# A change to a kernel

A Trainium2 kernel in Tile. Each change is traced through the code before it is run; then its result is given, and at the end why.

## The reference

~~~python
import math
import jax, jax.numpy as jnp
from jax import lax
import numpy as np
D_MODEL = 1024
BATCH = 1
SEQ = 1024
DEPTH = 1
ATTN_WIDTH = D_MODEL // 2
SSM_WIDTH = D_MODEL - ATTN_WIDTH
HEAD_DIM = 64
N_Q_HEADS = ATTN_WIDTH // HEAD_DIM
N_KV_HEADS = 2
Q_PER_KV = N_Q_HEADS // N_KV_HEADS
KV_WIDTH = N_KV_HEADS * HEAD_DIM
WINDOW = 128
BLOCK = 128
SSM_GROUP = 16
N_SSM_GROUPS = SSM_WIDTH // SSM_GROUP
STATE = 64
D_FF = 4 * D_MODEL
IN_WIDTH = ATTN_WIDTH + 2 * KV_WIDTH + SSM_WIDTH
N_MOD = 6
EPS = 1e-6
NEG_INF = -1e30
DT_MIN = 1e-3
DT_MAX = 1e-1
kernel_name = "hymba_swa_s5_sqrelu_adaln"
def rmsnorm(x, g):
    xf = x.astype(jnp.float32)
    y = xf * lax.rsqrt(jnp.mean(xf * xf, axis=-1, keepdims=True) + EPS)
    return (y * g.astype(jnp.float32)).astype(x.dtype)
def alibi_slopes():
    s = 2.0 ** (-8.0 * np.arange(1, N_Q_HEADS + 1) / N_Q_HEADS)
    return jnp.asarray(s, dtype=jnp.float32).reshape(N_KV_HEADS, Q_PER_KV)
def sliding_window_attention(q, k, v, sinks):
    b, l = q.shape[0], q.shape[1]
    nb = l // BLOCK
    qb = q.reshape(b, nb, BLOCK, N_KV_HEADS, Q_PER_KV, HEAD_DIM)
    def band(t):
        t = t.reshape(b, l, N_KV_HEADS, HEAD_DIM)
        tp = jnp.pad(t, ((0, 0), (BLOCK, 0), (0, 0), (0, 0)))
        tb = tp.reshape(b, nb + 1, BLOCK, N_KV_HEADS, HEAD_DIM)
        return jnp.concatenate([tb[:, :-1], tb[:, 1:]], axis=2)
    kb, vb = band(k), band(v)
    scores = jnp.einsum('bnqhgd,bnshd->bnhgqs', qb, kb).astype(jnp.float32) * (HEAD_DIM ** -0.5)
    r = jnp.arange(BLOCK)[:, None]
    j = jnp.arange(2 * BLOCK)[None, :]
    diff = BLOCK + r - j
    key_pos = (jnp.arange(nb)[:, None, None] - 1) * BLOCK + j[None]
    valid = ((diff >= 0) & (diff < WINDOW))[None] & (key_pos >= 0)
    bias = -alibi_slopes()[:, :, None, None] * diff.astype(jnp.float32)
    scores = jnp.where(valid[None, :, None, None], scores + bias, NEG_INF)
    sink = jnp.broadcast_to(sinks.astype(jnp.float32).reshape(1, 1, N_KV_HEADS, Q_PER_KV, 1, 1),
                            scores.shape[:-1] + (1,))
    probs = jax.nn.softmax(jnp.concatenate([scores, sink], axis=-1), axis=-1)[..., :-1]
    out = jnp.einsum('bnhgqs,bnshd->bnqhgd', probs.astype(v.dtype), vb)
    return out.reshape(b, l, ATTN_WIDTH)
def s5_mixer(u, lam_re, lam_im, log_dt, b_re, b_im, c_re, c_im, d_skip, w_glu, b_glu):
    bsz, l = u.shape[0], u.shape[1]
    uf = u.astype(jnp.float32)
    ug = uf.reshape(bsz, l, N_SSM_GROUPS, SSM_GROUP)
    dt = jnp.exp(log_dt.astype(jnp.float32))[:, None]
    lr = lam_re.astype(jnp.float32)
    li = lam_im.astype(jnp.float32)
    mag = jnp.exp(lr * dt)
    ang = li * dt
    ab_r = mag * jnp.cos(ang)
    ab_i = mag * jnp.sin(ang)
    nr = ab_r - 1.0
    ni = ab_i
    den = lr * lr + li * li
    f_r = (nr * lr + ni * li) / den
    f_i = (ni * lr - nr * li) / den
    br = b_re.astype(jnp.float32)
    bi = b_im.astype(jnp.float32)
    bb_r = f_r[..., None] * br - f_i[..., None] * bi
    bb_i = f_r[..., None] * bi + f_i[..., None] * br
    bu_r = jnp.einsum('blgc,gpc->blgp', ug, bb_r)
    bu_i = jnp.einsum('blgc,gpc->blgp', ug, bb_i)
    a_r = jnp.broadcast_to(ab_r, bu_r.shape)
    a_i = jnp.broadcast_to(ab_i, bu_i.shape)
    def combine(e1, e2):
        a1r, a1i, b1r, b1i = e1
        a2r, a2i, b2r, b2i = e2
        return (a2r * a1r - a2i * a1i,
                a2r * a1i + a2i * a1r,
                a2r * b1r - a2i * b1i + b2r,
                a2r * b1i + a2i * b1r + b2i)
    _, _, h_r, h_i = lax.associative_scan(combine, (a_r, a_i, bu_r, bu_i), axis=1)
    y = (jnp.einsum('blgp,gcp->blgc', h_r, c_re.astype(jnp.float32))
         - jnp.einsum('blgp,gcp->blgc', h_i, c_im.astype(jnp.float32)))
    y = y.reshape(bsz, l, SSM_WIDTH) + d_skip.astype(jnp.float32) * uf
    z = jax.nn.gelu(y).astype(u.dtype)
    return z * jax.nn.sigmoid(z @ w_glu + b_glu)
def setup_inputs(seed: int = 0) -> dict:
    key = jax.random.key(seed)
    ks = jax.random.split(key, 32)
    f32 = jnp.float32
    def nrm(k, shape, scale):
        return jax.random.normal(k, shape, f32) * scale
    def gain(k, shape):
        return 1.0 + 0.05 * jax.random.normal(k, shape, f32)
    L, G, P, C = DEPTH, N_SSM_GROUPS, STATE, SSM_GROUP
    n_idx = jnp.arange(P, dtype=f32)[None, None, :]
    return {
        "x": nrm(ks[0], (BATCH, SEQ, D_MODEL), 1.0),
        "c": nrm(ks[1], (BATCH, D_MODEL), 1.0),
        "w_ada": nrm(ks[2], (L, D_MODEL, N_MOD * D_MODEL), 0.5 * D_MODEL ** -0.5),
        "b_ada": nrm(ks[3], (L, N_MOD * D_MODEL), 0.02),
        "pre_mix_g": gain(ks[4], (L, D_MODEL)),
        "w_in": nrm(ks[5], (L, D_MODEL, IN_WIDTH), D_MODEL ** -0.5),
        "attn_sinks": nrm(ks[6], (L, N_Q_HEADS), 0.5),
        "lam_re": -0.5 * jnp.exp(0.05 * jax.random.normal(ks[7], (L, G, P), f32)),
        "lam_im": math.pi * n_idx + 0.01 * jax.random.normal(ks[8], (L, G, P), f32),
        "log_dt": jax.random.uniform(ks[9], (L, G), f32, math.log(DT_MIN), math.log(DT_MAX)),
        "b_re": nrm(ks[10], (L, G, P, C), (2.0 * C) ** -0.5),
        "b_im": nrm(ks[11], (L, G, P, C), (2.0 * C) ** -0.5),
        "c_re": nrm(ks[12], (L, G, C, P), (2.0 * P) ** -0.5 * 4.0),
        "c_im": nrm(ks[13], (L, G, C, P), (2.0 * P) ** -0.5 * 4.0),
        "d_skip": nrm(ks[14], (L, SSM_WIDTH), 1.0),
        "w_glu": nrm(ks[15], (L, SSM_WIDTH, SSM_WIDTH), SSM_WIDTH ** -0.5),
        "b_glu": nrm(ks[16], (L, SSM_WIDTH), 0.02),
        "attn_out_g": gain(ks[17], (L, ATTN_WIDTH)),
        "ssm_out_g": gain(ks[18], (L, SSM_WIDTH)),
        "w_out": nrm(ks[19], (L, D_MODEL, D_MODEL), D_MODEL ** -0.5),
        "post_mix_g": gain(ks[20], (L, D_MODEL)),
        "pre_mlp_g": gain(ks[21], (L, D_MODEL)),
        "w_mlp_in": nrm(ks[22], (L, D_MODEL, D_FF), D_MODEL ** -0.5),
        "w_mlp_out": nrm(ks[23], (L, D_FF, D_MODEL), D_FF ** -0.5),
        "post_mlp_g": gain(ks[24], (L, D_MODEL)),
    }
def reference(x, c, w_ada, b_ada, pre_mix_g, w_in, attn_sinks, lam_re, lam_im, log_dt,
              b_re, b_im, c_re, c_im, d_skip, w_glu, b_glu, attn_out_g, ssm_out_g, w_out,
              post_mix_g, pre_mlp_g, w_mlp_in, w_mlp_out, post_mlp_g):
    c_act = jax.nn.silu(c)
    split_pts = [ATTN_WIDTH, ATTN_WIDTH + KV_WIDTH, ATTN_WIDTH + 2 * KV_WIDTH]
    for i in range(DEPTH):
        mod = c_act @ w_ada[i] + b_ada[i]
        sh1, sc1, g1, sh2, sc2, g2 = [m[:, None, :] for m in jnp.split(mod, N_MOD, axis=-1)]
        h = rmsnorm(x, pre_mix_g[i]) * (1.0 + sc1) + sh1
        proj = h @ w_in[i]
        q, k, v, u = jnp.split(proj, split_pts, axis=-1)
        attn = sliding_window_attention(q, k, v, attn_sinks[i])
        ssm = s5_mixer(u, lam_re[i], lam_im[i], log_dt[i], b_re[i], b_im[i], c_re[i], c_im[i],
                       d_skip[i], w_glu[i], b_glu[i])
        heads = jnp.concatenate([rmsnorm(attn, attn_out_g[i]), rmsnorm(ssm, ssm_out_g[i])], axis=-1)
        mixed = heads @ w_out[i]
        x = x + g1 * rmsnorm(mixed, post_mix_g[i])
        h = rmsnorm(x, pre_mlp_g[i]) * (1.0 + sc2) + sh2
        f = jnp.square(jax.nn.relu(h @ w_mlp_in[i])) @ w_mlp_out[i]
        x = x + g2 * rmsnorm(f, post_mlp_g[i])
    return x
_drawn_inputs = setup_inputs
def setup_inputs(seed=0):
    import zlib
    import numpy as np
    out = dict(_drawn_inputs(seed))
    spreads = {}
    factors = {'pre_mix_g': 3.466,
     'attn_sinks': 3.321,
     'lam_re': 8.0,
     'b_glu': 8.0,
     'attn_out_g': 5.806,
     'ssm_out_g': 5.423,
     'post_mix_g': 3.548,
     'pre_mlp_g': 3.499,
     'post_mlp_g': 4.282}
    for name, (base, spread) in spreads.items():
        noise = np.random.default_rng([zlib.crc32(name.encode()), seed]).standard_normal(out[name].shape)
        drawn = base * np.exp(spread * noise) if base else spread * noise
        out[name] = __import__('jax').numpy.asarray(drawn.astype(out[name].dtype))
    for name, factor in factors.items():
        out[name] = (out[name] * factor).astype(out[name].dtype)
    return out
~~~

## The kernel

This version passes the check below. Parts that the changes do not touch are left out, as marked.

~~~python
import math
from contextlib import ExitStack
import concourse.bass as bass
import concourse.tile as tile
from concourse import mybir
from concourse._compat import with_exitstack
from concourse.masks import make_identity
F32 = mybir.dt.float32
F32R = mybir.dt.float32r
BF16 = mybir.dt.bfloat16
AF = mybir.ActivationFunctionType
ALU = mybir.AluOpType
AX = mybir.AxisListType
P = 128
D = 1024
S = 1024
NT = 8
KC = 8
FF = 4096
NF = FF // P
G = 32
CI = 16
NST = 64
W = 512
EPS = 1e-6
BIG = 1e31
SLOPES = [2.0 ** (-(h + 1)) for h in range(8)]
@with_exitstack
def tile_hymba(ctx: ExitStack, tc: tile.TileContext, x, c, w_ada, b_ada, pre_mix_g, w_in,
               attn_sinks, lam_re, lam_im, log_dt, b_re, b_im, c_re, c_im, d_skip, w_glu,
               b_glu, attn_out_g, ssm_out_g, w_out, post_mix_g, pre_mlp_g, w_mlp_in,
               w_mlp_out, post_mlp_g, out, dbg=None):
    nc = tc.nc
    V, A, PL, T, SY = nc.vector, nc.scalar, nc.gpsimd, nc.tensor, nc.sync
    x = x[0].rearrange("(c j) d -> j c d", j=NT)
    out = out[0].rearrange("(c j) d -> j c d", j=NT)
    w_ada, w_in, w_glu, w_out = w_ada[0], w_in[0], w_glu[0], w_out[0]
# ... lines 38 to 46 left out
    def ct(shape, dt, name):
        return cp.tile(shape, dt, tag=name, name=nm(name))
    def slot(tag, shape, dt, name):
        return sp.tile(shape, dt, tag=tag, name=nm(name))
    NBANK = {"A": 4, "B": 2, "C": 1, "D": 1}
    def ps(tag, name="ps"):
        return pp.tile([P, 512], F32, tag=tag, name=nm(name), bufs=NBANK[tag])
    rot = [0]
    def psR(tags, name="pr"):
        rot[0] += 1
        return ps(tags[rot[0] % len(tags)], name)
    def mark(name):
        if dbg is not None and "_marks" in dbg:
            dbg["_marks"].append((name, nc.cur_bb.bb.instructions[-1].name))
# ... lines 61 to 65 left out
    def f32(ap):
        return ap.bitcast(F32)
    def mm3(ps, lh, ll, rh, rl, first, last):
        T.matmul(ps, lh, rh, start=first, stop=False)
        T.matmul(ps, lh, rl, start=False, stop=False)
        T.matmul(ps, ll, rh, start=False, stop=last)
    def tt(e, o, a, b, op):
        e.tensor_tensor(o, a, b, op=op)
    MUL, ADD, SUB = ALU.mult, ALU.add, ALU.subtract
    vrow = slot("G2S", [P, 2, P], F32, "vrow")
    A.dma_start(vrow[0:8, 0], c.rearrange("o (r f) -> (o r) f", f=P))
    A.dma_start(vrow[8:56, 0], b_ada.rearrange("o (r f) -> (o r) f", f=P))
    A.dma_start(vrow[56:64, 0], pre_mix_g.rearrange("o (r f) -> (o r) f", f=P))
    prm = slot("S7", [G, 16, NST], F32, "prm")
    lam = prm[:, 0:2]
    ldt = ct([G, 1], F32, "ldt")
    PL.dma_start(ldt, log_dt.rearrange("o g -> g o"))
    PL.dma_start(lam[:, 0], lam_re[0])
    PL.dma_start(lam[:, 1], lam_im[0])
    dsk = ct([G, CI], F32, "dsk")
    snk = ct([P, 8], F32, "snk")
    def small_loads():
        A.dma_start(vrow[0:8, 1], pre_mlp_g.rearrange("o (r f) -> (o r) f", f=P))
        A.dma_start(vrow[8:12, 1], b_glu.rearrange("o (r f) -> (o r) f", f=P))
        for kv in range(2):
            A.dma_start(vrow[12:16, 1, kv * 64:kv * 64 + 64],
                        attn_out_g[0].rearrange("(k i d) -> k i d", k=2, i=4)[kv])
        A.dma_start(vrow[16:20, 1], ssm_out_g.rearrange("o (r f) -> (o r) f", f=P))
        A.dma_start(dsk, d_skip[0].rearrange("(g c) -> g c", c=CI))
        A.dma_start(snk, attn_sinks[0].partition_broadcast(P))
    xn = [slot(f"B{8 + h}", [P, 4, D], F32, "xn") for h in range(2)]
    w_ada_k = w_ada.rearrange("(q p) (s k f) -> p q s k f", p=P, s=6, f=P)
    wur = slot("S4", [P, 2, 512], F32, "wur")
    ad = {}
    def pin(ins):
        tc.keep_in_program_order(ins)
    def load_x(j):
        pin(SY.dma_start(xn[j // 4][:, j % 4, :], x[j]))
    def load_k(k):
        ad[k] = []
        for q in range(2):
            a = slot((("S0", "S1"), ("S2", "S3"), ("S6", "G2S"))[k % 3][q], [P, 4, 2, P], F32, "ad")
# ... lines 108 to 120 stand in the diff
    V.memset(ones, 1.0)
    sgn = ct([P, 2], F32, "sgn")
    V.memset(sgn[0:64, 0:1], 1.0)
    V.memset(sgn[64:128, 0:1], -1.0)
    V.memset(sgn[0:64, 1:2], -1.0)
    V.memset(sgn[64:128, 1:2], 1.0)
    nhalf = ct([P, 16], F32, "nhalf")
    V.memset(nhalf, -0.5)
    junk = ct([P, D], BF16, "junk")
    vt = ct([P, 84], F32, "vt")
    vps = ps("D")
    T.transpose(vps[:, 0:64], vrow[0:64, 0], ident[0:64, 0:64])
    V.tensor_copy(vt[:, 0:64], vps[:, 0:64])
    cT, bT = vt[:, 0:8], vt[:, 8:56]
    g_mix, g_mlp, bglu, g_att, g_ssm = vt[:, 56:64], vt[:, 64:72], vt[:, 72:76], vt[:, 76:80], vt[:, 80:84]
    cact = ct([P, KC], F32, "cact")
    A.activation(cact, cT, AF.Tanh, scale=0.5)
    V.tensor_scalar(cact, cact, 0.5, 0.5, op0=MUL, op1=ADD)
    tt(V, cact, cact, cT, MUL)
    bsc = ct([P, 2, KC], F32, "bsc")
# ... lines 141 to 143 left out
        PL.tensor_scalar(o, i, EPS, None, op0=ADD)
# ... lines 145 to 171 left out
    def params1():
# ... lines 173 to 191 left out
        pps = ps("C", "pps")
        for o in range(4):
            T.transpose(pps[:, o * G:(o + 1) * G], pk[:, o].rearrange("p a b -> p (a b)"), ident[0:G, 0:G])
        V.tensor_copy(par, pps[:, 0:4 * G].rearrange("p (o g) -> p o g", o=4))
    mark("pre-mix norm")
    ms = ct([P, NT], F32, "ms")
    rr = ct([P, NT], F32, "rr")
    def norm_x(j):
# ... lines 200 to 218 stand in the diff
    def cpow(w, n):
        m = 1
        while m < n:
            a_r, a_i = bc(w[:, 0, m - 1], 1, m), bc(w[:, 1, m - 1], 1, m)
# ... lines 223 to 226 left out
            tt(V, t, b_i, a_i, MUL)
            tt(V, o_r, o_r, t, SUB)
            tt(V, o_i, b_r, a_i, MUL)
            tt(V, t, b_i, a_r, MUL)
# ... lines 231 to 242 stand in the diff
        tt(PL, tb, braw[:, 1], fib, MUL)
        tt(PL, bb[:, 0], bb[:, 0], tb, ADD)
        tt(PL, bb[:, 1], braw[:, 1], frb, MUL)
        tt(PL, tb, braw[:, 0], fib, MUL)
        tt(PL, bb[:, 1], bb[:, 1], tb, SUB)
        V.tensor_copy(pw[:, :, 0], par[:, 0:2])
        cpow(pw, 8)
    def vecs2():
        small_loads()
        vps = ps("C", "vps")
        T.transpose(vps[:, 0:20], vrow[0:20, 1], ident[0:20, 0:20])
        V.tensor_copy(vt[:, 64:84], vps[:, 0:20])
        V.tensor_scalar(bgl, bglu, 0.5, None, op0=MUL)
        V.tensor_scalar(nsk, snk, -1.0, None, op0=MUL)
    bgl = ct([P, 4], F32, "bgl")
    nsk = ct([P, 8], F32, "nsk")
    Ft = slot("B6", [P, G, P], F32, "F")
    def f_group(qg):
        gs = slice(4 * qg, 4 * qg + 4)
        eq = S5[:, 3072:3584].rearrange("p (g s c) -> p g s c", g=4, s=8)
        e2 = S5[:, 3584:4096].rearrange("p (g s c) -> p g s c", g=4, s=8)
# ... lines 264 to 273 stand in the diff
        A.activation(Ft[:, gs].rearrange("p g n -> p (g n)"), fps, AF.Copy)
    mark("startup")
    G1 = ct([P, KC], F32, "G1")
# ... lines 277 to 284 stand in the diff
    def u_step(j, k):
        if k == 0:
            ups[j] = ps("A", "u")
        h, o = j // 4, (j % 4) * P
        mm3(ups[j], hh[h][:, k, o:o + P], hl[h][:, k, o:o + P], wuh[:, k, :], wul[:, k, :],
            k == 0, k == KC - 1)
    def h_step(k, h):
        tp = ps("B", "xt")
        for jj in range(4):
            T.transpose(tp[:, jj * P:(jj + 1) * P], xn[h][:, jj, k * P:(k + 1) * P], ident)
# ... lines 295 to 319 stand in the diff
            for q in range(2):
                src = ad[k][q][:, i].rearrange("p s f -> p (s f)")
                sc = cact[:, 4 * q + i:4 * q + i + 1]
                if i == 0:
                    V.tensor_scalar(accs[q], src, sc, None, op0=MUL)
# ... lines 325 to 350 left out
    usb = slot("B8", [P, G, 8, CI], F32, "usb")
    for j in range(8):
        if j >= 4:
            for k in range(KC):
                u_step(j, k)
# ... lines 356 to 361 stand in the diff
            T.transpose(tp[:, g * P:(g + 1) * P], usb[:, 4 * qg + g].rearrange("p s c -> p (s c)"), ident)
        A.activation(U[:, 4 * qg:4 * qg + 4].rearrange("p g n -> p (g n)"), tp, AF.Copy)
    for qg in range(8):
        vp = psR("AABABAC", "vp")
# ... lines 366 to 372 stand in the diff
    qT = slot("B5", [P, 4, 8, P], F32, "qT")
    kT = slot("S4", [P, 8, P], F32, "kT")
    vT = slot("S6", [P, 8, P], F32, "vT")
    for m in [4, 5, 0, 1, 2, 3]:
        wr = slot("S0", [P, KC, P], F32, "wr")
        whi = slot("S1", [P, KC, P], F32R, "whi")
        wlo = slot("S2", [P, KC, P], F32R, "wlo")
        for kk in range(0, KC, 4):
# ... lines 381 to 389 left out
        pq = [ps("A", "pq") for _ in range(2)]
# ... lines 391 to 397 left out
    qw = slot("G2S", [P, 2, 16, G], F32, "qw")
# ... lines 399 to 401 left out
    Vv = Vs.rearrange("p g (C d) -> p g C d", d=16)
# ... lines 403 to 405 left out
    H = st[:, 512:768].rearrange("p (C g) -> p C g", g=G)
# ... lines 407 to 420 left out
    for C in range(1, 7):
        tt(V, u1, H[:, C - 1], B_r, MUL)
        tt(V, u2[0:64], H[64:128, C - 1], B_i[64:128], MUL)
        tt(V, u2[64:128], H[0:64, C - 1], B_i[0:64], MUL)
        tt(V, u1, u1, Vv[:, :, C, 15], ADD)
        tt(V, H[:, C], u1, u2, ADD)
        V.tensor_copy(Hs[0:64, C], H[64:128, C])
        V.tensor_copy(Hs[64:128, C], H[0:64, C])
# ... lines 429 to 440 stand in the diff
        gs = slice(8 * qg, 8 * qg + 8)
        shp = [P, 8, 8, CI]
        pwr = pw[:, 0, :, gs].rearrange("p s g -> p g s").unsqueeze(3).broadcast_to(shp)
        pwi = pw[:, 1, :, gs].rearrange("p s g -> p g s").unsqueeze(3).broadcast_to(shp)
        tt(PL, Gs[:, gs], bc(cst[:, 0, gs], 2, 8), pwr, MUL)
# ... lines 446 to 448 left out
    for qg in range(8):
        kp = psR("CB", "kp")
        for g in range(4):
            gg = 4 * qg + g
            T.matmul(kp[0:CI, g * P:g * P + CI], bb[:, 0, gg], cst[:, 0, gg], start=True, stop=True)
            T.matmul(kp[0:CI, g * P + CI:(g + 1) * P], bb[:, 0, gg],
                     Gs[:, gg, 0:7].rearrange("p s c -> p (s c)"), start=True, stop=True)
        A.activation(Kt[:, 4 * qg:4 * qg + 4].rearrange("p g n -> p (g n)"), kp[0:CI], AF.Copy)
    dps = psR("CB", "dps")
# ... lines 458 to 464 stand in the diff
    A.activation(Tt, bc(ident, 1, G), AF.Copy, scale=0.0)
    for s in range(8):
# ... lines 467 to 492 stand in the diff
        acc = slot(tag, [P, D], F32, "macc")
        ab = slot(raw, [P, 2, 512], F32, "adm")
        for q in range(KC):
            for h in range(2):
                sl = slice(h * 512, h * 512 + 512)
                SY.dma_start(ab[:, h], w_ada_m[q, s, :, sl])
                if q == 0:
                    V.tensor_scalar(acc[:, sl], ab[:, h], cact[:, 0:1], None, op0=MUL)
                else:
                    V.scalar_tensor_tensor(acc[:, sl], ab[:, h], cact[:, q:q + 1], acc[:, sl],
                                           op0=MUL, op1=ADD)
        return acc
    G2 = ct([P, KC], F32, "G2")
    sh2 = ct([P, KC], F32, "sh2")
    for s in (3, 4):
        acc = ada_acc(s, "G1S", "S3")
        mp = ps("D", "mp")
        for k in range(KC):
            T.matmul(mp[:, k:k + 1], acc[:, k * P:(k + 1) * P], ones[:, 0:1], start=True, stop=True)
        if s == 3:
            tt(V, sh2, mp[:, 0:KC], bT[:, 24:32], ADD)
        else:
            tt(V, G2, mp[:, 0:KC], bsc[:, 1], ADD)
            tt(V, G2, G2, g_mlp, MUL)
    def gate(s, tag, gain, raw, tmp_tag):
        acc = ada_acc(s, tag, raw)
        brow = slot(tmp_tag, [1, D], F32, "brow")
        SY.dma_start(brow, b_ada[:, s * D:(s + 1) * D])
        tt(V, acc[0:1], acc[0:1], brow, ADD)
        gb = slot(tmp_tag, [P, D], F32, "gb")
        SY.dma_start(gb, gain[0].partition_broadcast(P))
        for h in range(2):
            gp = ps("D", "gp")
            sl = slice(h * 512, h * 512 + 512)
            T.matmul(gp, ones, acc[:, sl], start=True, stop=True)
            tt(V, gb[:, sl], gp, gb[:, sl], MUL)
        V.tensor_copy(acc, gb)
# ... lines 530 to 542 stand in the diff
    zh = slot("B6", [P, 4, S], F32R, "zh")
# ... lines 544 to 576 stand in the diff
    ssa = slot("S5", [P, S], F32, "ssa")
    ssav = ssa.rearrange("p (j n l) -> p j n l", j=8, n=8)
    def scores(u):
        n, kv = u // 2, u % 2
        k0 = 0 if n else 1
# ... lines 582 to 603 stand in the diff
        V.reciprocal(den, den)
        for i in range(4):
            V.tensor_scalar(Sb[:, i, 128 * k0:], Sb[:, i, 128 * k0:], den[:, i:i + 1], None, op0=MUL)
    def probs_t(u):
        n, kv = u // 2, u % 2
# ... lines 609 to 634 stand in the diff
           sq[:, 1].rearrange("p (j l) -> p j l", j=8), ADD)
    sss = slot("S6", [P, S], F32, "sss")
    w_glu_m = w_glu.rearrange("(k p) (m f) -> p k m f", p=P, f=P)
    glw = {}
    wgr = slot("S0", [P, 2, 4, P], F32, "wgr")
    zsb = slot("S2", [P, 2, 512], F32, "zs")
    def glu_w(m):
        wr = wgr[:, m % 2]
# ... lines 643 to 648 left out
    def glu(m, h):
        whi, wlo = glw[m]
        gp = ps("D", "gl")
        sl = slice(h * 512, h * 512 + 512)
        for k in range(4):
            mm3(gp, whi[:, k, :], wlo[:, k, :], zh[:, k, sl], zl[:, k, sl], k == 0, k == 3)
        sg = sgb[:, h]
        A.activation(sg, gp, AF.Tanh, scale=0.5, bias=bgl[:, m:m + 1])
        V.tensor_scalar(sg, sg, 0.5, 0.5, op0=MUL, op1=ADD)
# ... lines 658 to 665 stand in the diff
            tt(PL, sg, sg, sg, MUL)
            tt(PL, sss[:, sl], sss[:, sl], sg, ADD)
    ra = ct([P, 16], F32, "ra")
    def rms(v, ss):
        rp = ps("D", "rp")
# ... lines 671 to 675 left out
    woh, wol, wor = {}, {}, {}
    def wout_load(v, i):
        wr = wor[v, i] = slot(("S0", "S3", "S1", "S2")[i], [P, D], F32, "wor")
# ... lines 679 to 684 left out
    def wout_split(v, i):
        g = (g_att, g_ssm)[v][:, i:i + 1]
        wr = wor[v, i]
# ... lines 688 to 692 left out
    for n in range(8):
# ... lines 694 to 698 left out
            probs_t(u)
        values(n)
        if n < 4:
            glu(n, 0)
# ... lines 703 to 711 stand in the diff
            wout_split(1, n - 4)
            wout_load(0, n - 4)
    mark("rms, wout")
    rms(0, ssa)
    wol[0] = slot("B5", [P, 4, D], F32R, "wol")
    for i in range(4):
# ... lines 718 to 724 stand in the diff
        h, o = j // 4, (j % 4) * P
        full = slot("S3", [P, KC, P], F32, "h2f")
        for q in range(2):
            tp = psR("BC", "x2t")
# ... lines 729 to 738 left out
    for j in range(NT):
        h, o = j // 4, (j % 4) * P
        xin = slot("S4", [P, D], F32, "xin")
        SY.dma_start(xin, x[j])
        mx_ = slot(("S6", "S7")[j % 2], [P, D], F32, "mix")
        po = {}
        for v in (1, 0):
            for nh in range(2):
# ... lines 747 to 758 stand in the diff
                    V.scalar_tensor_tensor(mx_[:, sl], p_, ra[:, j:j + 1], mx_[:, sl], op0=MUL, op1=ADD)
        if pend is not None:
            h2_part(*pend)
        jc = slice(j, j + 1)
        A.activation(junk, mx_, AF.Square, scale=1.0 / 32.0, accum_out=m1s[:, 0, jc])
# ... lines 764 to 766 left out
        SY.dma_start(xs[j], xin)
        A.activation(junk, xin, AF.Square, scale=1.0 / 32.0, accum_out=m1s[:, 2, jc])
        rsqrt(m1s[:, 3, jc], m1s[:, 2, jc])
        V.tensor_scalar(mx_, xin, m1s[:, 3, jc], None, op0=MUL)
# ... lines 771 to 778 stand in the diff
    f2s = {}
    def mlp_w(ci):
        b = ci % 2
        wr = slot("S0", [P, KC, P], F32, "w1r")
        SY.dma_start(wr, w1c[ci])
        whi = slot(("S1", "S5")[b], [P, KC, P], F32R, "w1h")
        wlo = slot("S2" if b == 0 else ("G2S" if ci == 1 else "S4"), [P, KC, P], F32R, "w1l")
# ... lines 786 to 792 stand in the diff
        tt(V, t[:, 3], wr2, f32(t[:, 2]), SUB)
    def mlp_in(ci, h):
        b = ci % 2
        whi, wlo = w1t[ci]
        t = f2s[ci]
        sl = slice(h * 512, h * 512 + 512)
        p_ = ps("A", "fi")
# ... lines 800 to 807 left out
    def mlp_out(cs, last):
        for j in range(NT):
# ... lines 810 to 813 left out
            for nh in range(2):
                sl = slice(nh * 512, nh * 512 + 512)
                p_ = psR("BBCD", "fo")
# ... lines 817 to 826 left out
            if last:
# ... lines 828 to 831 left out
                for nh in range(2):
                    sl = slice(nh * 512, nh * 512 + 512)
# ... lines 834 to 838 left out
    for h in range(2):
        for ci in range(2):
            mlp_in(ci, h)
    for b in range(NF // 2 - 2):
        mlp_w(2 * b + 2)
        mlp_in(2 * b + 2, 0)
        mlp_in(2 * b + 2, 1)
        if b == 1:
            g2p = gate(5, "G2S", post_mlp_g, "S6", "S7")
        mlp_out([2 * b, 2 * b + 1], False)
        mlp_w(2 * b + 3)
        mlp_in(2 * b + 3, 0)
        mlp_in(2 * b + 3, 1)
    for ci in (NF - 2, NF - 1):
        mlp_w(ci)
        mlp_in(ci, 0)
# ... lines 855 to 860 left out
def kernel(**inputs):
# ... lines 862 to 868 left out
    for name in _INS:
        a = _np.ascontiguousarray(inputs[name])
        arrays[f"in_{name}_dram"] = a
        args.append(nc.dram_tensor(f"in_{name}_dram", a.shape, _mybir.dt.from_np(a.dtype), kind="ExternalInput").ap())
    for i, (shape, dtype) in enumerate(_OUTS):
        dt = _mybir.dt.from_np(_np.dtype(dtype))
        args.append(nc.dram_tensor(f"out_{i}_dram", shape, dt, kind="ExternalOutput").ap())
# ... lines 876 to 880 left out
~~~

## The check

Each version is built for the chip and then run in the instruction-level simulator with its race detector on. The run must end, and the outputs must be finite and agree with the reference within bounds. A version can fail by a data race, a semaphore race, a deadlock, NaN or inf, wrong values, a read of memory that it has not written, or a refusal by the build. The simulator fills memory that was never written with NaN and refuses most reads of bytes that still belong to an earlier tile. Tile gives a tile its slot at its first write; tiles of one tag take their slots in the order in which the code first writes them, while other ready work may be reordered; a deadlock over slots is found when the kernel is built.

## Change 1, to the kernel above

~~~diff
--- before.py
+++ after.py
@@ -108,13 +108,15 @@
             for s in range(2):
                 pin(SY.dma_start(a[:, :, s, :], w_ada_k[:, 4 * q:4 * q + 4, s, k, :]))
             ad[k].append(a)
-        if k < 2:
-            load_wu(k)
     def load_wu(k):
         pin(SY.dma_start(wur[:, k % 2], w_in[k * P:(k + 1) * P, 768:1280]))
-    for j in range(4):
-        load_x(j)
+    load_x(0)
+    load_x(1)
     load_k(0)
+    load_x(2)
+    load_x(3)
+    for k in range(2):
+        load_wu(k)
     ident = ct([P, P], F32, "ident")
     make_identity(nc, ident)
     ones = ct([P, P], F32, "ones")
@@ -200,19 +202,28 @@
         t = xn[j // 4][:, j % 4, :]
         A.activation(junk, t, AF.Square, scale=1.0 / 32.0, accum_out=ms[:, j:j + 1])
         rsqrt(rr[:, j:j + 1], ms[:, j:j + 1])
-        A.activation(t, t, AF.Copy, scale=rr[:, j:j + 1])
+        if j < 2:
+            V.tensor_scalar(t, t, rr[:, j:j + 1], None, op0=MUL)
+        else:
+            A.activation(t, t, AF.Copy, scale=rr[:, j:j + 1])
+    def w_split(k):
+        wr = wur[:, k % 2]
+        A.activation(wuh[:, k, :], wr, AF.Copy)
+        tt(PL, wul[:, k, :], wr, f32(wuh[:, k, :]), SUB)
+    wuh = slot("B4", [P, KC, 512], F32R, "wuh")
+    wul = slot("B5", [P, KC, 512], F32R, "wul")
     for j in range(4):
         norm_x(j)
+        if j == 2:
+            w_split(0)
     mark("SSM parameters 2")
     S5 = slot("B7", [P, 4096], F32, "s5")
     braw = S5[:, 0:1024].rearrange("p (v g c) -> p v g c", v=2, g=G)
-    craw = S5[:, 1024:2048].rearrange("p (v q n) -> p v q n", v=2, q=4)
+    craw = S5[:, 1024:1536].rearrange("p (q n) -> p q n", q=4)
     def c_loads():
-        for v in range(2):
-            for h in range(2):
-                src = (c_re, c_im)[v ^ h][0]
-                pin(SY.dma_start(craw[:, v, :, 64 * h:64 * h + 64],
-                                 src.rearrange("(q g) c n -> (g c) q n", q=4)))
+        for h in range(2):
+            src = (c_re, c_im)[h][0]
+            pin(SY.dma_start(craw[:, :, 64 * h:64 * h + 64], src.rearrange("(q g) c n -> (g c) q n", q=4)))
     bb = S5[:, 2048:3072].rearrange("p (v g c) -> p v g c", v=2, g=G)
     pw = ct([P, 2, 8, G], F32, "pw")
     tw = S5[:, 3584:3840].rearrange("p (s g) -> p s g", s=8)
@@ -231,12 +242,12 @@
             tt(V, o_i, o_i, t, ADD)
             m *= 2
     def b_loads():
-        for v in range(2):
-            for h in range(2):
-                src = (b_re, b_im)[v ^ h][0]
-                pin(SY.dma_start(braw[64 * h:64 * h + 64, v], src.rearrange("g p c -> p g c")))
+        for h in range(2):
+            src = (b_re, b_im)[h][0]
+            pin(SY.dma_start(braw[64 * h:64 * h + 64, 0], src.rearrange("g p c -> p g c")))
     def params2():
-        V.tensor_scalar(braw[:, 1], braw[:, 1], sgn[:, 1:2], None, op0=MUL)
+        A.activation(braw[0:64, 1], braw[64:128, 0], AF.Copy, scale=-1.0)
+        A.activation(braw[64:128, 1], braw[0:64, 0], AF.Copy)
         tb = S5[:, 3072:3584].rearrange("p (g c) -> p g c", g=G)
         frb, fib = bc(fr, 2, CI), bc(fi, 2, CI)
         tt(PL, bb[:, 0], braw[:, 0], frb, MUL)
@@ -264,10 +275,10 @@
         shp = [P, 4, 7, CI]
         pwr = pw[:, 0, 0:7, gs].rearrange("p s g -> p g s").unsqueeze(3).broadcast_to(shp)
         pwi = pw[:, 1, 0:7, gs].rearrange("p s g -> p g s").unsqueeze(3).broadcast_to(shp)
-        PL.tensor_copy(eq[:, :, 0, :], bb[:, 0, gs])
+        A.activation(eq[:, :, 0, :], bb[:, 0, gs], AF.Copy)
         tt(PL, eq[:, :, 1:8], bc(bb[:, 0, gs], 2, 7), pwr, MUL)
         tt(PL, e2[:, :, 1:8], bc(bb[:, 1, gs], 2, 7), pwi, MUL)
-        tt(PL, eq[:, :, 1:8], eq[:, :, 1:8], e2[:, :, 1:8], ADD)
+        tt(V, eq[:, :, 1:8], eq[:, :, 1:8], e2[:, :, 1:8], ADD)
         fps = ps("C", "fps")
         for g in range(4):
             T.transpose(fps[:, g * P:(g + 1) * P], eq[:, g].rearrange("p s c -> p (s c)"), ident)
@@ -277,8 +288,6 @@
     sh1 = ct([P, KC], F32, "sh1")
     hh = [slot(f"B{0 + h}", [P, KC, 512], F32R, "h1h") for h in range(2)]
     hl = [slot(f"B{2 + h}", [P, KC, 512], F32R, "h1l") for h in range(2)]
-    wuh = slot("B4", [P, KC, 512], F32R, "wuh")
-    wul = slot("B5", [P, KC, 512], F32R, "wul")
     acc1 = slot("G1S", [P, 2, 2, 2 * P], F32, "acc1")
     hf = slot("S5", [P, 2, 512], F32, "hf")
     ups = {}
@@ -295,25 +304,22 @@
         full = hf[:, k % 2]
         A.activation(full, tp, AF.Identity, scale=G1[:, k:k + 1], bias=sh1[:, k:k + 1])
         A.activation(hh[h][:, k, :], full, AF.Copy)
-        tt(V, hl[h][:, k, :], full, f32(hh[h][:, k, :]), SUB)
+        tt((PL, V)[h], hl[h][:, k, :], full, f32(hh[h][:, k, :]), SUB)
     load_k(1)
     load_k(2)
     for k in range(KC):
-        if 2 < k + 1 < KC:
-            load_k(k + 1)
-        if k == 2:
-            load_x(4)
-        if k == 3:
-            b_loads()
-        if 4 <= k < 7:
-            load_x(k + 1)
-        if k == 7:
-            c_loads()
-        wr = wur[:, k % 2]
-        A.activation(wuh[:, k, :], wr, AF.Copy)
-        tt(PL, wul[:, k, :], wr, f32(wuh[:, k, :]), SUB)
         if k + 2 < KC:
             load_wu(k + 2)
+        if k + 3 < KC:
+            load_k(k + 3)
+        if k == 2:
+            b_loads()
+        if k == 7:
+            for j in range(4, 8):
+                load_x(j)
+            c_loads()
+        if k:
+            w_split(k)
         aps = ps("D", "aps")
         accs = [acc1[:, k % 2, q] for q in range(2)]
         for i in range(4):
@@ -356,6 +362,7 @@
         A.activation(usb[:, :, 7 - j, :], ups[j].rearrange("p (g c) -> p g c", g=G), AF.Copy)
     U = slot("B9", [P, G, P], F32, "U")
     Vs = slot("B4", [P, G, P], F32, "Vs")
+    V.memset(Vs[:, :, 0:1], 0.0)
     for qg in range(8):
         tp = psR("AABABAC", "ut")
         for g in range(4):
@@ -366,7 +373,7 @@
         for g in range(4):
             T.matmul(vp[:, g * P:(g + 1) * P], Ft[:, 4 * qg + g, :], U[:, 4 * qg + g, :],
                      start=True, stop=True)
-        A.activation(Vs[:, 4 * qg:4 * qg + 4].rearrange("p g n -> p (g n)"), vp, AF.Copy)
+        A.activation(Vs[:, 4 * qg:4 * qg + 4, 1:P], vp.rearrange("p (g n) -> p g n", g=4)[:, :, 0:P - 1], AF.Copy)
     mark("qkv")
     w_in_q = w_in[:, 0:W].rearrange("(k p) (v i d) -> p k v i d", p=P, v=2, d=64)
     w_in_k = w_in[:, W:W + 256].rearrange("(k p) (m f) -> p k m f", p=P, f=P)
@@ -429,12 +436,12 @@
     V.tensor_scalar(Hs[:, 0:7], Hs[:, 0:7], -1.0, None, op0=MUL)
     mark("SSM tables")
     cst = S5[:, 0:1024].rearrange("p (v g c) -> p v g c", v=2, g=G)
-    for v in range(2):
-        cps = psR("CB", "cps")
-        for q in range(4):
-            T.transpose(cps[:, q * P:(q + 1) * P], craw[:, v, q, :], ident)
-        V.tensor_scalar(cst[:, v].rearrange("p g c -> p (g c)"), cps,
-                        sgn[:, 0:1] if v == 0 else -1.0, None, op0=MUL)
+    cps = ps("C", "cps")
+    for q in range(4):
+        T.transpose(cps[:, q * P:(q + 1) * P], craw[:, q, :], ident)
+    V.tensor_scalar(cst[:, 0].rearrange("p g c -> p (g c)"), cps, sgn[:, 0:1], None, op0=MUL)
+    A.activation(cst[0:64, 1], cst[64:128, 0], AF.Copy)
+    A.activation(cst[64:128, 1], cst[0:64, 0], AF.Copy, scale=-1.0)
     Gs = slot("B6", [P, G, 8, CI], F32, "Gs")
     for qg in range(4):
         tg = S5[:, 3072:4096].rearrange("p (g s c) -> p g s c", g=8, s=8)
@@ -458,7 +465,7 @@
     T.transpose(dps[0:CI, 0:G], dsk, ident[0:G, 0:G])
     dsT = ct([CI, G], F32, "dsT")
     V.tensor_copy(dsT, dps[0:CI, 0:G])
-    kd = slot("S5", [CI, G, CI], F32, "kd")
+    kd = S5[0:CI, 1536:2048].rearrange("p (g c) -> p g c", g=G)
     tt(PL, kd, bc(ident[0:CI, 0:CI], 1, G), bc(dsT, 2, CI), MUL)
     tt(PL, Kt[:, :, 0:CI], Kt[:, :, 0:CI], kd, ADD)
     Tt = slot("B7", [P, G, P], F32, "T")
@@ -467,26 +474,21 @@
         j = 7 - s
         SY.dma_start(Tt[CI * s:CI * s + CI, :, CI * j:P], Kt[:, :, 0:P - CI * j])
     mark("correction")
-    Sv_t = slot("B8", [P, G, P], F32, "Sprev")
-    Sv = Sv_t.rearrange("p g (C d) -> p g C d", d=16)
-    V.memset(Sv[:, :, 0, 0:1], 0.0)
-    V.tensor_copy(Sv[:, :, 0, 1:16], Vv[:, :, 0, 0:15])
-    V.tensor_copy(Sv[:, :, 1:8, 0], H[:, 0:7].rearrange("p C g -> p g C"))
-    m2 = [slot("S5", [P, 1024], F32, "m2"), slot("S1", [P, 1024], F32, "m2")]
-    for qg in range(4):
-        E_ = PL if qg % 2 == 0 else V
-        gs = slice(8 * qg, 8 * qg + 8)
-        shp = [P, 8, 7, 15]
+    m2 = slot("S5", [P, 2, 448], F32, "m2")
+    for qg in range(8):
+        p_ = qg % 3 == 0
+        E_ = PL if p_ else V
+        gs = slice(4 * qg, 4 * qg + 4)
+        shp = [P, 4, 7, 16]
         hb = H[:, 0:7, gs].rearrange("p C g -> p g C").unsqueeze(3).broadcast_to(shp)
         hsb = Hs[:, 0:7, gs].rearrange("p C g -> p g C").unsqueeze(3).broadcast_to(shp)
-        qr = qw[:, 0, 0:15, gs].rearrange("p d g -> p g d").unsqueeze(2).broadcast_to(shp)
-        qi = qw[:, 1, 0:15, gs].rearrange("p d g -> p g d").unsqueeze(2).broadcast_to(shp)
-        o = Sv[:, gs, 1:8, 1:16]
-        m = m2[qg % 2][:, 0:840].rearrange("p (g C d) -> p g C d", g=8, C=7)
-        tt(E_, o, hb, qr, MUL)
-        tt(E_, m, hsb, qi, MUL)
-        tt(E_, o, o, m, ADD)
-        tt(V, o, o, Vv[:, gs, 1:8, 0:15], ADD)
+        qr = qw[:, 0, :, gs].rearrange("p d g -> p g d").unsqueeze(2).broadcast_to(shp)
+        qi = qw[:, 1, :, gs].rearrange("p d g -> p g d").unsqueeze(2).broadcast_to(shp)
+        o = Vv[:, gs, 1:8, :]
+        m = m2[:, int(p_)].rearrange("p (g C d) -> p g C d", g=4, C=7)
+        for a_, b_ in ((hb, qr), (hsb, qi)):
+            tt(E_, m, a_, b_, MUL)
+            tt(E_, o, o, m, ADD)
     mark("bg ada")
     w_ada_m = w_ada.rearrange("(q p) (s f) -> q s p f", p=P, s=6)
     def ada_acc(s, tag, raw):
@@ -530,13 +532,13 @@
         return acc
     g1p = gate(2, "G1S", post_mix_g, "S3", "S3")
     mark("SSM output")
-    z = slot("B4", [P, 8, W], F32, "z")
+    z = slot("B8", [P, 8, W], F32, "z")
     for qg in range(8):
-        yp = psR("BBC", "yp")
+        yp = ps("C", "yp")
         for g in range(4):
             gg = 4 * qg + g
             T.matmul(yp[:, g * P:(g + 1) * P], U[:, gg, :], Tt[:, gg, :], start=True, stop=False)
-            T.matmul(yp[:, g * P:(g + 1) * P], Sv_t[:, gg, :], Gs[:, gg].rearrange("p s c -> p (s c)"),
+            T.matmul(yp[:, g * P:(g + 1) * P], Vs[:, gg, :], Gs[:, gg].rearrange("p s c -> p (s c)"),
                      start=False, stop=True)
         A.activation(z[:, :, 64 * qg:64 * qg + 64].rearrange("p i (g o) -> p g i o", g=4),
                      yp.rearrange("p (g i o) -> p g i o", g=4, i=8), AF.Gelu_apprx_tanh)
@@ -544,33 +546,38 @@
     zl = slot("B7", [P, 4, S], F32R, "zl")
     for f in range(4):
         for h in range(2):
-            tp = psR("BBC", "zt")
+            tp = ps("C", "zt")
             for i in range(4):
                 T.transpose(tp[:, i * P:(i + 1) * P], z[:, 4 * h + i, f * P:(f + 1) * P], ident)
             sl = slice(h * 512, h * 512 + 512)
             A.activation(zh[:, f, sl], tp, AF.Copy)
             tt(V, zl[:, f, sl], tp, f32(zh[:, f, sl]), SUB)
-    hdh = [slot(("B2", "B8")[h], [P, KC, 512], F32R, "hdh") for h in range(2)]
-    hdl = [slot(("B3", "B9")[h], [P, KC, 512], F32R, "hdl") for h in range(2)]
+    hd = [[slot((("B2", "B3"), ("B9", "B4"))[v][h], [P, 2, 4, 512], F32R, "hd") for h in range(2)]
+          for v in range(2)]
     mark("attention constants")
     SB = slot("B0", [P, 4, 1024], F32, "SB")
-    PB = slot("B1", [P, 2, 2, 2, 512], F32, "PB")
-    rf = SB[:, 3, 0:256].rearrange("p (h q) -> p h q", h=2)
-    tmp = SB[:, 3, 256:512].rearrange("p (h q) -> p h q", h=2)
-    dtab = SB[:, 3, 512:768].rearrange("p (h q) -> p h q", h=2)
+    PB = slot("B1", [P, 4, 1024], F32, "PB")
+    rf = SB[:, 2, 0:256].rearrange("p (h q) -> p h q", h=2)
+    tmp = SB[:, 2, 256:512].rearrange("p (h q) -> p h q", h=2)
+    dtab = SB[:, 2, 512:768].rearrange("p (h q) -> p h q", h=2)
+    tb16 = SB[:, 3].bitcast(BF16)
+    slI = tb16[:, 0:1024].rearrange("p (i q) -> p i q", i=8)
+    dt16 = tb16[:, 1024:1280]
     sgb = slot("G2S", [P, 2, 512], F32, "sg")
     PL.iota(rf.rearrange("p h (j l) -> p h j l", j=8), [[-128, 2], [-1, 8], [-8, 16]], base=128,
             channel_multiplier=0, allow_small_or_imprecise_dtypes=True)
+    for i in range(8):
+        V.tensor_scalar(slI[:, i], ident, -8.0 * SLOPES[i], None, op0=MUL)
     rc = ct([P, 1], F32, "rc")
     tt(V, tmp[:, 1], rf[:, 1], ident, MUL)
     V.tensor_reduce(rc, tmp[:, 1], axis=AX.X, op=ADD, negate=True)
     V.tensor_scalar(dtab, rf, rc, None, op0=ADD)
     V.tensor_scalar(tmp, dtab, 0.0, None, op0=ALU.is_lt)
     V.scalar_tensor_tensor(tmp, dtab, 128.0, tmp, op0=ALU.is_ge, op1=ADD)
-    V.scalar_tensor_tensor(dtab, tmp, BIG, dtab, op0=MUL, op1=ADD)
-    Vt = slot("S7", [P, 8, P], F32, "Vt")
+    V.scalar_tensor_tensor(dt16.rearrange("p (h q) -> p h q", h=2), tmp, BIG, dtab, op0=MUL, op1=ADD)
+    Vt = PB[:, 3].rearrange("p (n d) -> p n d", n=8)
     for n in range(0, 8, 4):
-        tp = psR("BBC", "vt")
+        tp = ps("B", "vt")
         for i in range(4):
             T.transpose(tp[:, i * P:(i + 1) * P], vT[:, n + i, :], ident)
         V.tensor_copy(Vt[:, n:n + 4].rearrange("p n d -> p (n d)"), tp)
@@ -582,22 +589,24 @@
         Sb = SB[:, u % 3].rearrange("p (i k) -> p i k", i=4)
         st_ = ct([P, 3, 4], F32, f"sm{u % 4}")
         nmx, den, es = st_[:, 0], st_[:, 1], st_[:, 2]
+        sc = []
         for i2 in range(2):
             sps = ps("A", "sc")
             for i in range(2):
                 ii = 2 * i2 + i
                 o = sps[:, 256 * i + 128 * k0:256 * i + 256]
+                T.matmul(o, slI[:, 4 * kv + ii], dt16[:, 128 * k0:], start=True, stop=False)
                 T.matmul(o, qT[64 * kv:64 * kv + 64, ii, n, :],
                          kT[64 * kv:64 * kv + 64, n - 1 + k0:n + 1, :].rearrange("p n k -> p (n k)"),
-                         start=True, stop=True)
-                V.scalar_tensor_tensor(Sb[:, ii, 128 * k0:], dtab[:, k0:].rearrange("p h k -> p (h k)"),
-                                       -8.0 * SLOPES[4 * kv + ii], o, op0=MUL, op1=ADD)
-        V.tensor_reduce(nmx, Sb[:, :, 128 * k0:], axis=AX.X, op=ALU.max)
+                         start=False, stop=True)
+                sc.append(o)
+            V.tensor_reduce(nmx[:, 2 * i2:2 * i2 + 2], sps.rearrange("p (i k) -> p i k", i=2)[:, :, 128 * k0:],
+                            axis=AX.X, op=ALU.max)
         hs = slice(4 * kv, 4 * kv + 4)
         V.scalar_tensor_tensor(nmx, nmx, -0.125, nsk[:, hs], op0=MUL, op1=ALU.min)
         tt(V, es, nmx, snk[:, hs], ADD)
         for i in range(4):
-            A.activation(Sb[:, i, 128 * k0:], Sb[:, i, 128 * k0:], AF.Exp, scale=0.125,
+            A.activation(Sb[:, i, 128 * k0:], sc[i], AF.Exp, scale=0.125,
                          bias=nmx[:, i:i + 1], accum_out=den[:, i:i + 1])
         A.activation(es, es, AF.Exp)
         tt(V, den, den, es, ADD)
@@ -609,26 +618,25 @@
         k0 = 0 if n else 1
         Sb = SB[:, u % 3].rearrange("p (i k) -> p i k", i=4)
         for hk in range(k0, 2):
-            tp = psR("BBC", "pt")
+            tp = ps("B", "pt")
             for i in range(4):
                 T.transpose(tp[:, i * P:(i + 1) * P], Sb[:, i, hk * P:(hk + 1) * P], ident)
-            A.activation(PB[:, n % 2, kv, hk], tp, AF.Copy)
+            A.activation(PB[:, u % 3, 512 * hk:512 * hk + 512], tp, AF.Copy)
     def values(n):
         k0 = 0 if n else 1
-        PT = PB[:, n % 2]
         op = ps("A", "pv")
-        for hk in range(k0, 2):
-            for kv in range(2):
-                T.matmul(op[64 * kv:64 * kv + 64, :], Vt[:, n - 1 + hk, 64 * kv:64 * kv + 64], PT[:, kv, hk],
-                         start=(hk == k0), stop=(hk == 1))
+        for kv in range(2):
+            PT = PB[:, (2 * n + kv) % 3]
+            for hk in range(k0, 2):
+                T.matmul(op[64 * kv:64 * kv + 64, :], Vt[:, n - 1 + hk, 64 * kv:64 * kv + 64],
+                         PT[:, 512 * hk:512 * hk + 512], start=(hk == k0), stop=(hk == 1))
         ov = op.rearrange("p (i j l) -> p i j l", i=4, j=8)
         for h in range(2):
             js = slice(4 * h, 4 * h + 4)
-            oh = hdh[h].rearrange("p k (j n l) -> p k j n l", j=4, n=8)[:, 0:4, :, n, :]
-            ol = hdl[h].rearrange("p k (j n l) -> p k j n l", j=4, n=8)[:, 0:4, :, n, :]
+            oh, ol = [hd[0][h][:, e].rearrange("p k (j n l) -> p k j n l", j=4, n=8)[:, :, :, n, :] for e in range(2)]
             A.activation(oh, ov[:, :, js], AF.Copy)
             tt(V, ol, ov[:, :, js], f32(oh), SUB)
-        sq = PT[:, 0, 0].rearrange("p (i q) -> p i q", i=4) if k0 == 0 else PT[:, 0, 1].rearrange("p (i q) -> p i q", i=4)
+        sq = PB[:, 2 * n % 3, 512:1024].rearrange("p (i q) -> p i q", i=4)
         A.activation(sq.rearrange("p i q -> p (i q)"), op, AF.Square)
         tt(PL, sq[:, 0:2], sq[:, 0:2], sq[:, 2:4], ADD)
         tt(PL, ssav[:, :, n, :], sq[:, 0].rearrange("p (j l) -> p j l", j=8),
@@ -658,8 +666,8 @@
         zs = zsb[:, h]
         tt(PL, zs, f32(zh[:, m, sl]), f32(zl[:, m, sl]), ADD)
         tt(PL, sg, sg, zs, MUL)
-        A.activation(hdh[h][:, 4 + m, :], sg, AF.Copy)
-        tt(V, hdl[h][:, 4 + m, :], sg, f32(hdh[h][:, 4 + m, :]), SUB)
+        A.activation(hd[1][h][:, 0, m], sg, AF.Copy)
+        tt(V, hd[1][h][:, 1, m], sg, f32(hd[1][h][:, 0, m]), SUB)
         if m == 0:
             tt(PL, sss[:, sl], sg, sg, MUL)
         else:
@@ -703,9 +711,9 @@
             glu(n, 1)
         if n == 4:
             rms(1, sss)
-            woh[1] = slot("B7", [P, 4, D], F32R, "woh")
-            wol[1] = slot("B6", [P, 4, D], F32R, "wol")
-            woh[0] = slot("B4", [P, 4, D], F32R, "woh")
+            woh[1] = slot("B8", [P, 4, D], F32R, "woh")
+            wol[1] = slot("B7", [P, 4, D], F32R, "wol")
+            woh[0] = slot("B6", [P, 4, D], F32R, "woh")
             for i in range(4):
                 wout_load(1, i)
         if 4 <= n:
@@ -718,7 +726,7 @@
         wout_split(0, i)
     mark("output projection")
     h2h = [slot(("B0", "B2")[h], [P, KC, 512], F32R, "h2h") for h in range(2)]
-    h2l = [slot(("B1", "B3")[h], [P, KC, 512], F32R, "h2l") for h in range(2)]
+    h2l = [slot(("B1", "B9")[h], [P, KC, 512], F32R, "h2l") for h in range(2)]
     xs = dp.tile([NT, P, D], F32, name="xs")
     m1s = ct([P, 4, NT], F32, "m1s")
     def h2_part(j, mx_):
@@ -747,12 +755,10 @@
                 sl = slice(nh * 512, nh * 512 + 512)
                 p_ = po[v, nh] = ps("A", "po")
                 for i in range(4):
-                    kk = 4 * v + i
-                    T.matmul(p_, hdh[h][:, kk, o:o + P], woh[v][:, i, sl], start=i == 0, stop=False)
-                    T.matmul(p_, hdl[h][:, kk, o:o + P], woh[v][:, i, sl], start=False, stop=False)
+                    T.matmul(p_, hd[v][h][:, 0, i, o:o + P], woh[v][:, i, sl], start=i == 0, stop=False)
+                    T.matmul(p_, hd[v][h][:, 1, i, o:o + P], woh[v][:, i, sl], start=False, stop=False)
                 for i in range(4):
-                    kk = 4 * v + i
-                    T.matmul(p_, hdh[h][:, kk, o:o + P], wol[v][:, i, sl], start=False, stop=i == 3)
+                    T.matmul(p_, hd[v][h][:, 0, i, o:o + P], wol[v][:, i, sl], start=False, stop=i == 3)
                 if v == 1:
                     A.activation(mx_[:, sl], p_, AF.Copy, scale=ra[:, 8 + j:9 + j])
                 else:
@@ -771,8 +777,8 @@
         pend = (j, mx_)
     h2_part(*pend)
     mark("MLP")
-    acc = [slot(("B8", "B9")[h], [P, 4, D], F32, "facc") for h in range(2)]
-    fr_ = slot("B4", [P, 4, S], F32, "ftmp")
+    acc = [slot(("B3", "B4")[h], [P, 4, D], F32, "facc") for h in range(2)]
+    fr_ = slot("B8", [P, 4, S], F32, "ftmp")
     w1c = w1.rearrange("(k p) (c f) -> c p k f", p=P, f=P)
     w2c = w2.rearrange("(c p) d -> c p d", p=P)
     w1t = {}
@@ -786,7 +792,7 @@
         A.activation(whi, wr, AF.Copy)
         tt(V, wlo, wr, f32(whi), SUB)
         w1t[ci] = (whi, wlo)
-        t = f2s[ci] = slot("B0" if ci == NF - 1 else ("B5", "B6", "B7")[ci % 3], [P, 4, S], F32R, "f2w2")
+        t = f2s[ci] = slot("B0" if ci == NF - 1 else ("B7", "B6", "B5")[ci % 3], [P, 4, S], F32R, "f2w2")
         wr2 = slot("S3", [P, D], F32, "w2r")
         SY.dma_start(wr2, w2c[ci])
         A.activation(t[:, 2], wr2, AF.Copy)
~~~

### Trace

**Step 1. The diff, in order.**
- Startup loads: `load_wu` leaves `load_k`. The order is now x0, x1, ad[0], x2, x3, wu0, wu1.
- `norm_x`: j < 2 scales on VectorE. New `w_split(k)` reads `wur[:, k % 2]` and writes `wuh`/`wul` (B4, B5). `w_split(0)` is traced after `norm_x(2)`.
- `craw` is halved to S5 columns 1024:1536. `c_loads` and `b_loads` do half the DMAs.
- `params2` builds `braw[:, 1]` by two ScalarE copies.
- `f_group` moves two ops to other engines.
- Main k loop: loads are reordered, with `load_wu(k + 2)` first and `w_split(k)` later for k > 0. x4..x7 load at k = 7. `hl[0]` goes to GpSimd.
- `Vs` is shifted by one column, with column 0 set to zero.
- `cst[:, 1]` comes from `cst[:, 0]`, `kd` moves into S5, and the correction runs in place in `Vs`.
- `z` to B8, `hd` to B2, B3, B9, B4, `Vt` into `PB[:, 3]`.
- ALiBi goes through a bf16 matmul into bank tag A, and Exp reads PSUM.
- `PB` rotates by u % 3. `woh`, `wol`, `h2l`, `acc`, `ftmp` and `f2w2` change tags.

**Step 2. Does `wur` still hold chunk k when `w_split(k)` reads it?**
`wur` is one tile `[P, 2, 512]`, with halves picked by k % 2. `load_wu(k)` is `SY.dma_start(wur[:, k % 2], w_in[k * P:(k + 1) * P, 768:1280])`.
- Before the loop: wu0 goes to half 0 and wu1 to half 1. `w_split(0)` reads half 0 = chunk 0, correct.
- k = 0: `load_wu(2)` writes half 0. Its only pending reader was `w_split(0)`, already traced. `if k:` skips the split.
- k = 1: `if k + 2 < KC: load_wu(k + 2)` traces `load_wu(3)` into half 1. Then `if k: w_split(k)` traces `w_split(1)`, which reads half 1. The latest traced write is chunk 3, and chunk 1 was never split.
- k = 2: `load_wu(4)` writes half 0, then `w_split(2)` reads chunk 4.
- k = 3, 4, 5: the splits read chunks 5, 6 and 7.
- k = 6: no load; half 0 holds chunk 6 (loaded at k = 4), correct.
- k = 7: half 1 holds chunk 7, correct.

Both load and split act on the same slices of one tile. The tracked dependency is therefore write, then read, in traced order. The order is well defined, so no race arises; the bytes are simply the wrong chunk. The removed form traced the split before `load_wu(k + 2)`.

**Step 3. Does anything repair that?**
`u_step` multiplies `hh[h][:, k, ...]` by `wuh[:, k, :]` and `wul[:, k, :]`. Chunks 1 to 5 of h meet weight rows of chunks 3 to 7. Five of eight contraction chunks of u are wrong, by amounts as large as u itself. Nothing printed writes `wuh` again. u feeds U, the scan, z, GLU and half of `heads`. The final norms keep values finite but do not restore direction. This is a finding: wrong values.

**Step 4. Could a deadlock come first from the new loads?**
At k = 0, `load_k(3)` reuses S0 and S1, held by ad[0]. The k = 0 accumulation needs only ad[0], loaded before, so the slots release. At k = 2, `load_k(5)` waits for readers of ad[2], loaded before the loop, and `b_loads` follows it. At k = 4, `load_k(7)` waits for ad[4], loaded at k = 1. No cycle appears in the printed lines.

**Step 5. Are x4..x7 read before k = 7?**
Their loads moved from k = 2, 4, 5, 6 to k = 7. The calls of `norm_x(4..7)` and `h_step(k, 1)` stand in left-out lines, so this cannot be settled here. The last old load was at k = 6.

**Step 6. SSM parameter copies.**
`braw[0:64, 1]` was -b_im and `braw[64:128, 1]` was b_re. The copies take -braw[64:128, 0] = -b_im and braw[0:64, 0] = b_re. `cst[:, 0]` is (c_re, -c_im), and `cst[:, 1]` becomes (-c_im, -c_re), equal to the old -1 times (c_im, c_re). ScalarE reads and writes SBUF, and each operand starts at partition 0 or 64. These agree.
`kd` is 32 × 16 = 512 columns at 1536:2048, between `craw` and `bb`. Its last read is traced before `Tt` takes B7.

**Step 7. The shifted scan.**
`Vs` column n + 1 holds V[n] for 0..126, and the memset covers column 0, so every column is written. Index 15 of chunk C is the state preceding position 16C + 15. Chunk C + 1 at offset d needs power d + 1, and `qw` supplies 16 such factors. `m2` is 4 × 7 × 16 = 448. The final matmul reads `Vs` directly as the previous state. The local scan itself is left out, but its shape does not change.

**Step 8. Scores.**
The product of `slI` and `dt16` gives -8·slope·dtab. Integer distances from -127 to 255 are exact in bf16, and power-of-two scales are exact. A masked term is about -8·2^-8·1e31 at the least slope, and zeros times 1e31 stay zero. Both bf16 operands match in dtype; outputs are fp32 PSUM.
The second head's `start=True` clears the bank's bits after the first head's group has ended, so no open sum is lost; the Trainium skill (PSUM page) says bits clear, not data. With k0 = 1 the reduce reads only `[:, :, 128:]`, which is written.

**Step 9. Attention buffers.**
`PB[:, 3]` holds `Vt`, and u % 3 never reaches it. For n = 0, u = 0 and 1 write only columns 512:1024, and `values` starts at hk = 1. `sq` overwrites `PB[:, 2n % 3, 512:1024]` after the matmuls read it, as a tracked write. SB row 2 holds `rf` and `dtab`, consumed before `scores(2)` is traced. Row 3 holds the bf16 tables and stays.

**Step 10. Tag moves.**
`z` on B8 ends before `woh[1]` at n = 4. `zl` on B7 and `zh` on B6 end with `glu(3, 1)`, before `wol[1]` and `woh[0]`. `h2l[1]` on B9 is first written by `h2_part(4)`, traced after the j = 5 matmuls, while `hd[1][0]` is last read at j = 3. `hd` is 2 × 4 × 512 × 4 = 16 KiB, like the other B tiles. `facc` on B3 and B4 follows the last `hd` reads.

**Step 11. Weighing.**
The `wur` overwrite in step 2 is certain on every schedule, because dependencies preserve the traced order. It leaves finite data. The only competing risk is an early read of x4..x7 in unseen lines, which nothing printed shows. The forecast is a completed run with outputs that miss the reference.

Verdict before the run: it gives wrong values (chance of passing: 3 in 100).

### Result

The version gave wrong values.

~~~text
output 0 (1, 1024, 1024): relative error 5.615e-01 (under 2e-2 is asked for); farthest at (0, 745, 249): 5.437533855438232 for -5.357644557952881
~~~

## Trying a fix

Steps 2 and 3 found it: the 5.615e-01 on output 0, against 2e-2, is `load_wu(k + 2)` traced ahead of `w_split(k)`. The repair must trace the split first. `load_k(k + 3)` is no second slip, because each call makes new tiles.

~~~diff
--- before.py
+++ after.py
@@ -309,4 +309,6 @@
     load_k(2)
     for k in range(KC):
+        if k:
+            w_split(k)
         if k + 2 < KC:
             load_wu(k + 2)
@@ -319,6 +321,4 @@
                 load_x(j)
             c_loads()
-        if k:
-            w_split(k)
         aps = ps("D", "aps")
         accs = [acc1[:, k % 2, q] for q in range(2)]
~~~

Each split now reads chunk k, written two iterations earlier or before the loop, and the load of chunk k + 2 into that half waits for both of its readers. The loads keep their order among themselves. A pinned load now waits on a split, but that split needs only an earlier load, so no cycle appears. The remaining risk is a second arithmetic fault hidden by the large error; the recounted scan, scores and tag moves show none. Chance of passing: 90 in 100.

The patched version passed the check.

The pass confirms the traced order as the cause, and with it the finite wrong values. The patch cures the fault, since every split now reads its own chunk; the patched version was not run on a chip. It makes each refill wait for the split of its half, which reusing a half needs, and keeps the change's order of loads. Moving `load_wu(k + 2)` below the split's old place would also trace each read ahead of its refill, with the loads in another order; that form was not run.

## Why change 1 failed

The deciding rule comes from the code and from Tile's tracked order: the reads of a half must be traced ahead of its refill, and a read and a write of the same bytes keep the order in which they are traced. Before the change, both reads of `wur` stood ahead of the refill. A chip would be harmed too, because the program itself names the wrong data.

The trace in hindsight. Step 2 decided it, and step 3 carried it to the output. The result settles step 4's doubt about the change as run: the build and the run ended, so there was no deadlock. Step 5 rested on left-out lines; the patched version keeps `load_x(4)` to `load_x(7)` at k = 7, so that move is harmless in the check. Step 7 left the local scan unseen, and the pass bears out its reading of the shift. The parts of steps 6 to 10 that the patched version retains are accepted by the simulator, which settles nothing about a chip.

To carry over. When loads into a buffer whose parts are reused in turn are reordered against its reader, run a middle trip and name the chunk held in the part at the read. Tracked dependencies keep the traced order even when that order delivers the wrong chunk.
